# A change to a kernel

A Trainium2 kernel in raw Bass. Each change is traced through the code before it is run; then its result is given, and at the end why.

## The inputs

From the reference program:

~~~python
D_MODEL = 1024
BATCH = 1
SEQ = 1024
DEPTH = 2
DEC_BATCH = 8
DEC_SEQ = 4
PAST_LEN = 256
PAGE_SIZE = 128
N_MIXERS = 2
N_CONV_LAYERS = (DEPTH + 1) // 2
N_ATTN_LAYERS = DEPTH // 2
N_HEADS = 16
HEAD_DIM = D_MODEL // N_HEADS
CONV_WIDTH = 3
D_FF = 2816
Q_BLOCK = 128
NORM_EPS = 1e-6
SB_BIAS_MEAN = -6.0
kernel_name = "hybrid_shortconv_stickbreaking_convffn_step"
_drawn_inputs = setup_inputs
def setup_inputs(seed: int = 0) -> dict:
    key = jax.random.key(seed)
    ks = jax.random.split(key, 24)
    n_pages = PAST_LEN // PAGE_SIZE
    n_used = DEC_BATCH * n_pages
    n_pool = (5 * n_used + 3) // 4
    nrm = jax.random.normal
    f32 = jnp.float32
    d, w = D_MODEL, CONV_WIDTH
    perm = jax.random.permutation(ks[0], n_pool)[:n_used]
    page_table = perm.reshape(DEC_BATCH, n_pages).astype(jnp.int32)
    return {
        "x_prompt": nrm(ks[1], (BATCH, SEQ, d), f32),
        "x_sample": nrm(ks[2], (DEC_BATCH, DEC_SEQ, d), f32),
        "cache_k": nrm(ks[3], (N_ATTN_LAYERS, n_pool, PAGE_SIZE, N_HEADS, HEAD_DIM), f32),
        "cache_v": nrm(ks[4], (N_ATTN_LAYERS, n_pool, PAGE_SIZE, N_HEADS, HEAD_DIM), f32),
        "state_conv": nrm(ks[5], (N_CONV_LAYERS, DEC_BATCH, w - 1, d), f32),
        "state_ffn": nrm(ks[6], (DEPTH, DEC_BATCH, w - 1, D_FF), f32),
        "page_table": page_table,
        "norm_mix": 1.0 + 0.02 * nrm(ks[7], (DEPTH, d), f32),
        "norm_ffn": 1.0 + 0.02 * nrm(ks[8], (DEPTH, d), f32),
        "norm_final": 1.0 + 0.02 * nrm(ks[9], (d,), f32),
        "w_sc_in": nrm(ks[10], (N_CONV_LAYERS, d, 3 * d), f32) * d ** -0.5,
        "w_sc_dw": nrm(ks[11], (N_CONV_LAYERS, w, d), f32) * w ** -0.5,
        "w_sc_out": nrm(ks[12], (N_CONV_LAYERS, d, d), f32) * d ** -0.5,
        "w_qkv": nrm(ks[13], (N_ATTN_LAYERS, d, 3 * d), f32) * d ** -0.5,
        "w_o": nrm(ks[14], (N_ATTN_LAYERS, d, d), f32) * d ** -0.5,
        "sb_bias": SB_BIAS_MEAN + 0.5 * nrm(ks[19], (N_ATTN_LAYERS, N_HEADS), f32),
        "w_ffn_up": nrm(ks[15], (DEPTH, d, 2 * D_FF), f32) * d ** -0.5,
        "w_ffn_dw": nrm(ks[16], (DEPTH, w, D_FF), f32) * w ** -0.5,
        "b_ffn_dw": 0.01 * nrm(ks[17], (DEPTH, D_FF), f32),
        "w_ffn_down": nrm(ks[18], (DEPTH, D_FF, d), f32) * D_FF ** -0.5,
    }
def setup_inputs(seed=0):
    import zlib
    import numpy as np
    out = dict(_drawn_inputs(seed))
    spreads = {}
    factors = {'norm_final': 8.123,
     'sb_bias': 29.728,
     'b_ffn_dw': 8.0,
     'cache_k': 8.0,
     'cache_v': 8.0,
     'w_o': 8.0}
    for name, (base, spread) in spreads.items():
        noise = np.random.default_rng([zlib.crc32(name.encode()), seed]).standard_normal(out[name].shape)
        drawn = base * np.exp(spread * noise) if base else spread * noise
        out[name] = __import__('jax').numpy.asarray(drawn.astype(out[name].dtype))
    for name, factor in factors.items():
        out[name] = (out[name] * factor).astype(out[name].dtype)
    return out
~~~

## The kernel

This version passes the check below. Parts that the changes do not touch are left out, as marked.

~~~python
import concourse.bass as bass
from concourse import mybir
from contextlib import ExitStack
P = 128
D = 1024
KC = D // P
SEQ = 1024
NB, NT = 8, 4
NS = NB * NT
T = SEQ + NS
TJ = 3
TW = T // TJ
# ... lines 13 to 28 left out
RAW, SPLIT = 2, 3
UNROLL = RAW * SPLIT
# ... lines 31 to 33 left out
TRIP_FILLS = 4 + KC
FULL = {}
FREE = {}
def _count():
    full, free = [0, 0], [0, 0]
    def phase(name, full0, full1, free0=None, free1=None):
        FULL[name] = tuple(full)
        FREE[name] = tuple(free)
        full[0] += full0
        full[1] += full1
        free[0] += full0 if free0 is None else free0
        free[1] += full1 if free1 is None else free1
    phase("sc_in", N_SC_IN // 2 - 1, N_SC_IN // 2, N_SC_IN // 2, N_SC_IN // 2)
    phase("sc_out", KC // 2 - 1, KC // 2, KC // 2, KC // 2)
    phase("ffn0", (FFN_OUT - KC) // 2, (FFN_OUT - KC) // 2)
    phase("wo", KC // 2 - 1, KC // 2, KC // 2, KC // 2)
    phase("ffn1", (FFN_OUT - KC) // 2, (FFN_OUT - KC) // 2)
    phase("end", 0, 0)
_count()
M_SC, M_FFN = 0, (KC, KC + FC)
BLOCKS = TJ * KC
# ... lines 55 to 67 stand in the diff
MEANS_IN = ((16,), (14, 19))
# ... lines 69 to 75 stand in the diff
WIDTH = [P * (i + 1) for i in TILE]
WIDE = [i >= 4 for i in TILE]
N_WIDE = sum(WIDE)
CHUNKS = 3 * TJ
PER_HEAD = 2 * STEPS
PER_TURN = 2 * (STEPS + N_WIDE)
PER_SECOND = 2 * N_WIDE
PER_VALUES = STEPS + N_WIDE
# ... lines 84 to 102 left out
def build(nc, x_in, weights, taps_sc, taps_ffn, state_sc, state_ffn, gains, bias_heads, bias_rows,
# ... lines 104 to 109 left out
    with ctx:
# ... lines 111 to 129 left out
        h_hi = sb("h_hi", [P, KC, T], f32r)
        h_lo = sb("h_lo", [P, KC, T], f32r)
        h_end = top[0]
        raw = [sb(f"raw{n}", [P, D]) for n in range(RAW)]
        w_hi = [sb(f"w_hi{n}", [P, D], f32r) for n in range(SPLIT)]
        w_lo = [sb(f"w_lo{n}", [P, D], f32r) for n in range(SPLIT)]
        mean = sb("mean", [P, P])
# ... lines 137 to 161 left out
        total = sb("total", [P, T])
        c_gate = [sb(f"c_gate{n}", [P, T]) for n in range(2)]
        new_ffn = sb("new_ffn", [P, FC, (1 + NB) * (CW - 1)])
        rstd2 = total
        quad = sb("quad", [P, TW])
# ... lines 167 to 200 left out
        def result(s):
            return out[s][:, :, 0:TW]
# ... lines 203 to 205 left out
        def projected(n):
            return bank[n // 3][:, n % 3, 0:TW]
        def tokens(j):
            return slice(j * TW, (j + 1) * TW)
# ... lines 210 to 217 left out
        def square_of(nth, c):
            n = c % SQUARE_RING
            return (square + (c_gate if nth else y))[n // TJ][:, tokens(n % TJ)]
        def sem(name):
            return ctx.enter_context(nc.semaphore(name))
        raw_loaded = [sem(f"raw_loaded{n}") for n in range(RAW)]
        w_high = sem("w_high")
        w_split = sem("w_split")
# ... lines 226 to 231 stand in the diff
        x_loaded = [sem(f"x_loaded{f}") for f in range(KC)]
        x_rest = [[sem(f"x_rest{j}{g}") for g in range(2)] for j in range(1, TJ)]
        gain_loaded = sem("gain_loaded")
        squared_rstd = sem("squared_rstd")
        c_scaled = sem("c_scaled")
        y_scaled = sem("y_scaled")
        s_o_rows = sem("s_o_rows")
        s_o_turned = sem("s_o_turned")
# ... lines 240 to 243 left out
        quads = sem("quads")
        quad_copied = sem("quad_copied")
# ... lines 246 to 251 left out
        made = sem("made")
# ... lines 253 to 263 left out
        rstd_made = sem("rstd_made")
# ... lines 265 to 267 left out
        squared = sem("squared")
        summed = sem("summed")
        h_high = sem("h_high")
        h_ready = sem("h_ready")
# ... lines 272 to 317 left out
        def _(sp):
            def load_tile(n, slot):
                sp.wait_ge(w_split, n + 1)
                sp.dma_start(raw[slot][:, :], weights[ds(n, 1), :, :].rearrange("o p n -> p (o n)")).then_inc(raw_loaded[slot], 16)
            sp.sem_inc(w_split, RAW)
# ... lines 323 to 339 left out
            for n in range(2, UNROLL):
                load_tile(n, n % RAW)
# ... lines 342 to 345 left out
            early = T_WO + SPLIT + 1
            assert early % UNROLL == 0
            with sp.Fori(1, early // UNROLL) as i:
                for u in range(UNROLL):
                    load_tile(i * UNROLL + u, u % RAW)
# ... lines 351 to 379 left out
            with sp.Fori(0, rest // UNROLL) as i:
                for u in range(UNROLL):
                    load_tile(i * UNROLL + (early + u), u % RAW)
            for n in range(rest - rest % UNROLL, rest):
                load_tile(early + n, n % RAW)
            store_y(sp, 0)
        @block.gpsimd
        def _(pool):
            def split_tile(n, slot, ring, nth):
                pool.wait_ge(raw_loaded[slot], nth * 16)
                pool.wait_ge(w_used, n + 1)
                pool.sem_inc(split_begun, 1)
                nc.gpsimd.tensor_copy(w_hi[ring][:, :], raw[slot][:, :]).then_inc(w_high, 1)
                pool.wait_ge(w_high, n + 1)
                nc.gpsimd.tensor_tensor(w_lo[ring][:, :], raw[slot][:, :], w_hi[ring][:, :].bitcast(f32),
                                        ALU.subtract).then_inc(w_split, 1)
            pool.sem_inc(w_used, SPLIT - 1)
            pool.wait_ge(raw_loaded[0], 16)
            for half in range(2):
                cols = slice(half * D // 2, (half + 1) * D // 2)
                nc.gpsimd.tensor_copy(w_hi[0][:, cols], raw[0][:, cols]).then_inc(first_high, 1)
# ... lines 401 to 408 stand in the diff
            with pool.Fori(1, N_TILES // UNROLL) as i:
                for u in range(UNROLL):
                    split_tile(i * UNROLL + u, u % RAW, u % SPLIT, i * (UNROLL // RAW) + (u // RAW + 1))
            for n in range(N_TILES - N_TILES % UNROLL, N_TILES):
                split_tile(n, n % RAW, n % SPLIT, n // RAW + 1)
            for j in range(TJ - 1):
                pool.wait_ge(rstd_made, TJ * 4 + j + 1)
                for f in range(Y_BY_DVE[j], KC):
# ... lines 417 to 420 left out
        def _(pe):
            def three(o, w, c0, hi, lo, first, last, counts=False):
                mm = nc.tensor.matmul(o, w_hi[w][:, c0:c0 + P], hi, start=first, stop=False)
                if counts:
                    mm.then_inc(w_used, 1)
                nc.tensor.matmul(o, w_hi[w][:, c0:c0 + P], lo, start=False, stop=False)
                return nc.tensor.matmul(o, w_lo[w][:, c0:c0 + P], hi, start=False, stop=last)
            def mean_of(nth, j, n):
                pe.wait_ge(summed, summed_by(nth, j))
                nc.tensor.matmul(projected(n), mean[:, :], total[:, tokens(j)], start=True, stop=True).then_inc(mean_full, 1)
            def means(nth):
                for j in range(2):
                    mean_of(nth, j, 6 + j)
            def last_mean(nth):
                pe.wait_ge(root_made, TJ * nth + 1)
                mean_of(nth, 2, 6)
            def linear(tile, ring, s, fill, midway=None):
                pe.wait_ge(w_split, tile + (RAW + 1))
                pe.wait_ge(taken[s], fill + 1)
                for k in range(KC):
                    for j in range(TJ):
                        mm = three(out[s][:, j, 0:TW], ring, k * P, h_hi[:, k, tokens(j)],
                                   h_lo[:, k, tokens(j)], k == 0, k == KC - 1, k == j == 0)
                    if midway is not None:
# ... lines 445 to 463 stand in the diff
                for j in range(TJ):
                    for k in range(KC):
                        mm = three(out[s][:, j, 0:TW], tile % SPLIT, k * P, h_hi[:, k, tokens(j)],
                                   h_lo[:, k, tokens(j)], k == 0, k == KC - 1, k == j == 0)
                    mm.then_inc(block_full, 1)
            def tiles_of(name, tile0, h_base):
                for k in range(KC):
                    s = (k + 1) % 2
                    fill = FREE[name][s] + k // 2
                    if k == 0:
                        first_linear(tile0, s, fill, h_base)
                    elif k == KC - 1:
                        last_linear(tile0 + k, s, fill)
                    else:
                        linear(tile0 + k, (tile0 + k) % SPLIT, s, fill)
            def up(tile, ring0, k0, name, trip, h_base=None, norm=None):
                for n in range(4):
                    s = (k0 + n + 1) % 2
                    fill = trip * TRIP_FILLS + (FREE[name][s] + (k0 + n) // 2)
                    if n == 0 and h_base is not None:
                        first_linear(tile, s, fill, h_base)
                        means(norm)
                    else:
                        linear(tile + n, (ring0 + n) % SPLIT, s, fill,
                               (lambda k: k == 2 and last_mean(norm)) if n == 1 and norm is not None else None)
            def down(tile, ring0, k0, name, trip, slot, group, early_release):
# ... lines 490 to 493 left out
                for f, kk in order:
                    s = (k0 + f + 1) % 2
                    if f == 0:
                        pe.wait_ge(w_split, tile + (RAW + 1 + kk))
                        pe.wait_ge(a_ready, group * 2 + (3 + kk))
                    if kk == 0:
                        pe.wait_ge(taken[s], trip * TRIP_FILLS + (FREE[name][s] + (k0 + f) // 2 + 1))
                    for j in range(TJ):
                        mm = three(out[s][:, j, 0:TW], (ring0 + kk) % SPLIT, f * P,
                                   a_hi[:, slot, kk, j * TW:(j + 1) * TW],
                                   a_lo[:, slot, kk, j * TW:(j + 1) * TW], kk == 0, kk == 1,
                                   j == 0 and (f, kk) in (order[0], release))
                    if kk == 1:
                        mm.then_inc(full[s], 1)
            def last_down(tile, name_after, group, base, nth, mean_after):
                for kk in range(2):
                    pe.wait_ge(w_split, tile + (RAW + 1 + kk))
                    pe.wait_ge(a_ready, group * 2 + (3 + kk))
                for c in range(BLOCKS):
                    j, f = c // KC, c % KC
                    if c in (0, TJ):
                        s = RING_BANK[c] // TJ
                        pe.wait_ge(taken[s], FREE[name_after][s] + 1)
                    if c >= RING:
                        pe.wait_ge(block_taken, base + c - RING + 1)
                    for kk in range(2):
                        mm = three(projected(RING_BANK[c % RING]), (tile + kk) % SPLIT, f * P, a_hi[:, 0, kk, tokens(j)],
                                   a_lo[:, 0, kk, tokens(j)], kk == 0, kk == 1,
                                   (c, kk) in ((0, 0), (BLOCKS - 1, 1)))
                    mm.then_inc(block_full, 1)
                    if c in QUADS_IN[nth // 4]:
                        sum_four(nth, QUADS_IN[nth // 4].index(c))
                    if c in mean_after:
                        fold_mean(nth, mean_after.index(c))
# ... lines 528 to 540 stand in the diff
                name = f"ffn{layer}"
                t0 = (T_FFN0, T_FFN1)[layer]
                g0 = layer * PAIRS
                up(t0, t0, 0, name, 0, (H_FFN0, H_FFN1)[layer], (1, 3)[layer])
                for i in range(FFN_TRIPS):
                    for n in range(2):
                        r0 = t0 + 4 + 6 * n
                        k0 = 4 + (4 + KC) * n
                        up(i * 12 + r0, r0, k0, name, i)
                        down(i * 12 + (r0 + 4), r0 + 4, k0 + 4, name, i, n, i * 2 + (g0 + n), n == 1)
# ... lines 551 to 577 stand in the diff
            ffn(0)
            def scores(count, s, par):
                i, width = TILE[s], WIDTH[s]
                pe.wait_ge(keep_done, count(PER_HEAD, 2 * s + 2))
                for n0 in range(0, width, 512):
                    n1 = min(n0 + 512, width)
                    for h in range(2):
                        rows = slice(DH * h, DH * h + DH)
# ... lines 586 to 590 left out
            def project(count, n, bank_n, chunks=range(KC), h_base=None):
                w, j = n // TJ, n % TJ
                ring = (T_QKV + w) % SPLIT
                for k in chunks:
                    if k == 0 and j == 0:
                        pe.wait_ge(w_split, count(3, T_QKV + w + (RAW + 1)))
                    if h_base is not None:
                        pe.wait_ge(h_ready, h_base + j * KC + k + 1)
                    mm = three(projected(bank_n), ring, k * P, h_hi[:, k, j * TW:(j + 1) * TW],
                               h_lo[:, k, j * TW:(j + 1) * TW], k == 0, k == KC - 1, j == k == 0)
                    if k == KC - 1:
                        mm.then_inc(lin_full, 1)
            def turn(count, s, u):
                for h in range(2):
# ... lines 605 to 608 left out
                    elif s == 0:
                        pe.wait_ge(v_ready, count(2, 2))
                    elif WIDE[s - 1]:
# ... lines 612 to 614 left out
                    for b in blocks(s, u):
                        mm = nc.tensor.transpose(turned[h][:, (b - 4 * u) * P:(b - 4 * u + 1) * P],
                                                 beta[s % 2][h][:, b * P:(b + 1) * P], ident[:, :])
                    mm.then_inc(turn_done, 1)
            def turn_v(count):
                pe.wait_ge(lin_taken, count(CHUNKS, CHUNKS))
                pe.wait_ge(first_copied, count(PER_HEAD, FIRST_0))
                for b in range(QT):
                    mm = nc.tensor.transpose(turned[b // 4][:, b % 4 * P:(b % 4 + 1) * P],
                                             v_t[:, b * P:(b + 1) * P], ident[:, :])
                mm.then_inc(v_turned, 1)
            def values(count, s, u, new_values=False):
                i = TILE[s]
                if u == 0:
# ... lines 629 to 633 left out
                    elif s == 4:
# ... lines 635 to 638 left out
                for b in blocks(s, u):
                    for h in range(2):
                        cols = slice(DH * h, DH * h + DH)
                        mm = nc.tensor.matmul(attended[cols, i % 4 * P:(i % 4 + 1) * P], v_rows[:, b, cols],
                                              w[h][:, b - 4 * u, :], start=b == 0, stop=b == i)
                mm.then_inc(pv_done, 1)
            def attend(count, after, par):
                for s in range(STEPS):
# ... lines 647 to 653 left out
                    elif WIDE[s - 1]:
                        values(count, s - 1, 1)
                    ahead = {0: 6, STEPS - 1: KC}.get(s, 0)
# ... lines 657 to 671 left out
            for n in range(CHUNKS):
                if n < RING:
                    pe.wait_ge(block_taken, TAKEN_FFN0 + BLOCKS - RING + n + 1)
# ... lines 675 to 677 left out
                if n == 0:
                    fold_mean(2, 1)
                    sum_four(2, QUADS - 1)
                if n == 1:
                    fold_mean(2, 2)
# ... lines 683 to 687 left out
            def turn_new():
                pe.wait_ge(v_copied, KC)
                pe.wait_ge(att_out, 2 * (KC - 1) + OUT_0)
                for c in range(KC):
                    to = (sample_bank, attended)[c // 4]
                    mm = nc.tensor.transpose(to[0:NS, c % 4 * P:(c % 4 + 1) * P], v_s[:, c, :], ident[:, :])
                mm.then_inc(s_vturned, 1)
# ... lines 695 to 723 left out
            def sample_values(bp):
# ... lines 725 to 731 left out
                for page in range(PAGES):
                    for r in range(0, P, 32):
                        b, g = r // 64, r // 32 % 2
                        mm = nc.tensor.matmul(sample_bank[r:r + 32, :], w_ts[:, page, r:r + 32],
                                              page_v(2 * (bp % 2) + b, page)[:, g, :], start=False,
                                              stop=page == PAGES - 1, skip_group_check=True)
                mm.then_inc(s_full, 1)
            def sample_out(bp):
                pe.wait_ge(s_o_rows, bp + 1)
                for cc in range(KC // 2):
                    mm = nc.tensor.transpose(sample_bank[:, cc * P:(cc + 1) * P], o_rows[:, cc * P:(cc + 1) * P], ident[:, :])
                mm.then_inc(s_o_turned, 1)
            def attend_last(count):
                for s in range(STEPS):
# ... lines 746 to 751 left out
                    elif WIDE[s - 1]:
# ... lines 753 to 755 left out
                    elif s:
# ... lines 757 to 769 left out
            sum_four(4, QUADS - 1)
            fold_mean(4, 2)
        @block.scalar
        def _(act):
            def act_op(o, i, func=ACT.Copy, **kw):
                return nc.scalar.activation(o, i, func, **kw)
            act.dma_start(gain[:, :, :], gains).then_inc(gain_loaded, 16)
            for f in range(0, KC, 2):
                act.dma_start(x[:, f, tokens(0)], x_in[f, :, tokens(0)]).then_inc(x_loaded[f], 16)
            act.sem_inc(convolved, 2)
            def high(nth, f, j):
                act_op(h_hi[:, f, tokens(j)], x[:, f, tokens(j)], scale=gain[:, nth, f:f + 1]).then_inc(h_high, 1)
            def square_block(nth, f, j, nth_square):
                if nth_square >= 2:
                    act.wait_ge(summed, SUM_BASE[nth] + nth_square - 1)
# ... lines 785 to 794 stand in the diff
            def root(nth, j, n):
                act.wait_ge(mean_full, TJ * nth + j + 1)
                act_op(total[:, tokens(j)], projected(n), ACT.Sqrt, bias=eps[:, 0:1]).then_inc(root_made, 1)
            def roots(nth):
                for j in range(TJ):
                    root(nth, j, 6 + j % 2)
            def copy_gate(m):
                n, k = m % 2, 3 * m
                s = (k + 1) % 2
                act.wait_ge(convolved, m + 1)
                act.wait_ge(full[s], FULL["sc_in"][s] + k // 2 + 1)
                act_op(wide(c_gate[n][:, :]), result(s)).then_inc(taken[s], 1)
            def first_norm():
                act.preload_act_table(ACT.Sqrt)
                for j in range(TJ):
                    for f in range(KC):
                        act.wait_ge(x_loaded[f] if j == 0 else x_rest[j - 1][2 * f // KC], 16)
                        high(0, f, j)
                    if j == 1:
# ... lines 814 to 829 stand in the diff
                    s = (f + 1) % 2
                    act.wait_ge(taken[s], FREE[name][s] + f // 2 + 2)
                    if f >= 2:
                        act.wait_ge(summed, SUM_BASE[nth] + f - 1)
                    act_op(square[f % 2][:, :], x[:, f, :], ACT.Square).then_inc(squared, 1)
                for j in range(TJ):
                    act.wait_ge(block_full, base + j + 1)
                    for f in range(KC - 1):
# ... lines 838 to 842 left out
            def norm_of_ffn():
                act.preload_act_table(ACT.Sqrt)
                for c in range(BLOCKS):
                    act.wait_ge(block_taken, TAKEN_FFN0 + c + 1)
                    high(2, c % KC, c // KC)
                    square_in_ring(2, c)
                    if c in COPY_AT:
                        copy_sums(2, COPY_AT.index(c))
                    if c == ROOT_AT:
                        root(2, 0, MEAN_BANK)
                root(2, 1, MEAN_BANK)
                copy_sums(2, 2)
                root(2, 2, MEAN_BANK)
            def final_norm():
                act.preload_act_table(ACT.Sqrt)
                for c in range(BLOCKS):
                    j, f = c // KC, c % KC
                    act.wait_ge(block_taken, TAKEN_FFN1 + c + 1)
                    square_in_ring(4, c)
                    if f >= Y_BY_DVE[j]:
                        act_op(y_rows[:, f, tokens(j)], x[:, f, tokens(j)], scale=gain[:, 4, f:f + 1]).then_inc(y_gained, 1)
                    if c in FINAL_ROOT_AT:
                        root(4, FINAL_ROOT_AT.index(c), MEAN_BANK)
                    if c in FINAL_COPY_AT:
                        copy_sums(4, FINAL_COPY_AT.index(c))
                copy_sums(4, 2)
                root(4, 2, MEAN_BANK)
            def split_mixed(ready, begun=0):
                for j in range(TJ):
                    for f in range(begun if j == 0 else 0, KC):
                        ready(f, j)
                        act_op(h_hi[:, f, tokens(j)], mixed[:, f, tokens(j)]).then_inc(h_high, 1)
            def split_early(chunks):
                act.wait_ge(s_scored, NB // 2)
                for f in chunks:
                    act_op(h_hi[:, f, tokens(0)], mixed[:, f, tokens(0)]).then_inc(h_high, 1)
            def samples(m, par, states, kept):
                tokens = ext[par][:, CW - 1 + SEQ:CW - 1 + T].rearrange("p (b t) -> p b t", t=NT)
                act_op(smp[par][:, :, CW - 1:], tokens).then_inc(smp_full, 1)
                act_op(smp[par][:, :, 0:CW - 1], states).then_inc(smp_full, 1)
                act_op(kept[:, 0:CW - 1], ext[par][:, SEQ:SEQ + CW - 1]).then_inc(smp_full, 1)
                act_op(kept[:, CW - 1:].rearrange("p (b t) -> p b t", t=CW - 1),
                       tokens[:, :, NT - CW + 1:]).then_inc(smp_full, 1)
            def ffn_chunk(m, par, chunk, layer, k, trip, slot, group):
                name = f"ffn{layer}"
                s = (k + 1) % 2
                act.wait_ge(taken[s], trip * TRIP_FILLS + (FREE[name][s] + k // 2 + 2))
                samples(m, par, st_ffn[:, ds(chunk + layer * FC, 1), :, :].rearrange("p o b t -> p (o b) t"),
                        new_ffn[:, ds(chunk, 1), :].rearrange("p o t -> p (o t)"))
                act_op(bias_now[par][:, :], tap_ffn[:, ds(chunk + layer * FC, 1), CW:CW + 1].rearrange("p o t -> p (o t)")
# ... lines 893 to 895 left out
                act_op(y[par][:, :], y[par][:, :], ACT.Silu, bias=bias_now[par][:, :]).then_inc(silued, 1)
                s = (k + 2) % 2
                act.wait_ge(taken[s], trip * TRIP_FILLS + (FREE[name][s] + (k + 1) // 2 + 2))
                if par == 0 and group is not None:
                    act.wait_ge(taken[0], group)
                act_op(a_hi[:, slot, par, :], y[par][:, :]).then_inc(a_high, 1)
            def ffn(layer):
# ... lines 903 to 906 left out
                with act.Fori(0, FFN_TRIPS) as i:
                    for n in range(2):
                        k0 = (4 + KC) * n + 4
                        for p in range(2):
                            ffn_chunk(i * 4 + (m0 + 2 + 2 * n + p), p, i * 4 + (2 + 2 * n + p), layer,
                                      k0 + 2 * p, i, (n + 1) % 2, i * TRIP_FILLS + (FREE[name][0] + (k0 - 1) // 2 + 2))
# ... lines 913 to 915 left out
            act.wait_ge(made, 2)
# ... lines 917 to 919 left out
            act_op(bias_h[:, 1, :], bias_h[:, 0, :], scale=-1.0).then_inc(negated, 1)
            act_op(bias_r[:, 1:2], bias_r[:, 0:1], scale=-1.0).then_inc(negated, 1)
            for m in range(KC):
# ... lines 923 to 926 left out
                act.wait_ge(taken[s], FREE["sc_in"][s] + k // 2 + 2)
# ... lines 928 to 930 left out
            def mixed_ready(f, j):
                if f == 0:
                    act.wait_ge(block_full, B_SC_IN + j + 1)
                elif f == KC - 1:
                    act.wait_ge(mixed_made, j + 1)
            s = (3 * (KC - 2) + 2 + 1) % 2
            act.wait_ge(taken[s], FREE["sc_in"][s] + (3 * (KC - 2) + 2) // 2 + 2)
# ... lines 938 to 945 left out
            def new_tokens(count, dst, src, copied):
                act_op(dst[:, ds(count(1, 0), 1), :].rearrange("p o t -> p (o t)"), src[:, SEQ:T]).then_inc(copied, 1)
            def bias_of(count, par):
                act_op(bias_pair[par][:, :, :], bias_h[:, :, ds(count(2, 0), 2)]).then_inc(pair_bias_set, 1)
# ... lines 950 to 988 left out
            def take_attended(count, s, u, half):
                act.wait_ge(pv_done, count(PER_VALUES, values_done(s, u) + VALUES_0))
                act_op(mixed[:, ds(count(1, 0), 1), 512 * half:512 * half + 512].rearrange("p o t -> p (o t)"),
                       attended).then_inc(att_out, 1)
            def attend(count, after, par):
                for s in range(STEPS):
                    if s == 0:
                        store_v(count)
                    elif WIDE[s - 1]:
# ... lines 998 to 1000 left out
                    elif after is not None:
# ... lines 1002 to 1024 left out
            def copy_new():
                act.wait_ge(s_vturned, 1)
                for n, bank_n in enumerate((sample_bank, attended)):
                    act_op(v_new[:, 512 * n:512 * n + 512], bank_n[0:NS, :]).then_inc(s_vnew, 1)
            def sample_sigmoids(bp):
# ... lines 1030 to 1033 left out
                act_op(beta_s[:, :], z, ACT.Sigmoid, bias=bias_r[:, 0:1]).then_inc(s_beta, 1)
                act_op(keep_s[:, :], z, ACT.Sigmoid, scale=-1.0, bias=bias_r[:, 1:2]).then_inc(s_keep, 1)
            def sample_copy(bp):
# ... lines 1037 to 1039 left out
                act_op(w_ts[:, 0:PAGES, :].rearrange("p a b -> p (a b)"), sample_bank[:, 0:PAST])
                act_op(w_ts[0:NS, PAGES, :], sample_bank[0:NS, PAST:PAST + P]).then_inc(s_wt, 1)
            def sample_rows(bp):
# ... lines 1043 to 1045 left out
                act_op(o_rows[:, :], sample_bank).then_inc(s_o_rows, 1)
            def attend_last(count):
                for s in range(STEPS):
# ... lines 1049 to 1051 left out
                    elif WIDE[s - 1]:
# ... lines 1053 to 1072 left out
            def attended_all(f, j):
                if j == 0:
                    act.wait_ge(att_out, 2 * KC + OUT_0)
                elif f == 0 and j == 1:
                    act.wait_ge(s_full, NB // 2)
                elif f == 0:
# ... lines 1079 to 1089 left out
        def _(dve):
            V = nc.vector
            for s in range(2):
                dve.sem_inc(taken[s], 1)
            dve.sem_inc(scanned, 2)
            dve.sem_inc(keep_done, 2)
            dve.sem_inc(k_stored, 16)
            dve.sem_inc(k_copied, 1)
            dve.sem_inc(q_copied, 1)
            dve.sem_inc(turn_done, TURN_0)
            dve.sem_inc(pv_done, VALUES_0)
            dve.sem_inc(first_copied, FIRST_0)
            dve.sem_inc(att_out, OUT_0)
            dve.sem_inc(a_ready, 2)
            dve.sem_inc(weighed, 1)
            V.memset(mean[:, :], 1.0 / D).then_inc(made, 1)
            V.memset(eps[:, :], EPS).then_inc(made, 1)
            V.memset(fold[:, :], 1.0 / 32).then_inc(made, 1)
            for n in range(2):
                V.memset(ext[n][:, 0:CW - 1], 0.0).then_inc(made, 1)
            def low(nth, f, j):
                dve.wait_ge(h_high, H_BASE[nth] + KC * j + f + 1)
                V.scalar_tensor_tensor(h_lo[:, f, tokens(j)], x[:, f, tokens(j)], gain[:, nth, f:f + 1],
                                       h_hi[:, f, tokens(j)].bitcast(f32), ALU.mult, ALU.subtract).then_inc(h_ready, 1)
            def sum_block(nth, f, j, nth_sum):
                dve.wait_ge(squared, SQ_BASE[nth] + nth_sum + 1)
                if f == 0:
                    V.tensor_copy(total[:, tokens(j)], square[0][:, tokens(j)]).then_inc(summed, 1)
                else:
                    dve.wait_ge(summed, SUM_BASE[nth] + nth_sum)
                    V.tensor_tensor(total[:, tokens(j)], total[:, tokens(j)], square[f % 2][:, tokens(j)],
                                    ALU.add).then_inc(summed, 1)
            def invert(nth, j):
                dve.wait_ge(root_made, TJ * nth + j + 1)
                V.reciprocal(rstd[:, tokens(j)], total[:, tokens(j)]).then_inc(rstd_made, 1)
            def invert_all(nth):
                for j in range(TJ):
                    invert(nth, j)
                dve.wait_ge(rstd_made, TJ * (nth + 1))
            H_BASE = {0: H_SC_IN, 1: H_FFN0, 2: H_QKV, 3: H_FFN1}
            def first_norm():
# ... lines 1131 to 1137 stand in the diff
                    n = SUM_BASE[nth] + f
                    dve.wait_ge(squared, SQ_BASE[nth] + f + 1)
                    if f == 0:
                        V.tensor_copy(total[:, :], square[0][:, :]).then_inc(summed, 1)
                    else:
                        dve.wait_ge(summed, n)
                        V.tensor_tensor(total[:, :], total[:, :], square[f % 2][:, :], ALU.add).then_inc(summed, 1)
                f, added = KC - 1, TJ * (nth // 2)
                s = (f + 1) % 2
                for j in range(TJ):
                    dve.wait_ge(block_full, base + j + 1)
                    V.tensor_tensor(x[:, f, tokens(j)], x[:, f, tokens(j)], out[s][:, j, 0:TW], ALU.add).then_inc(x_added, 1)
# ... lines 1150 to 1154 left out
                dve.sem_inc(taken[s], 1)
                invert_all(nth)
            def add_block(base, c):
                j, f = c // KC, c % KC
                dve.wait_ge(block_full, base + c + 1)
                V.tensor_tensor(x[:, f, tokens(j)], x[:, f, tokens(j)], projected(RING_BANK[c % RING]), ALU.add).then_inc(block_taken, 1)
            def norm_of_ffn():
                for c in range(BLOCKS + 1):
                    if c < BLOCKS:
# ... lines 1164 to 1166 left out
            def final_norm():
                for c in range(BLOCKS):
                    add_block(B_FFN1, c)
                    if c in FINAL_ROOT_AT:
                        invert(4, FINAL_ROOT_AT.index(c))
                for j in range(1, TJ):
                    if j == TJ - 1:
                        invert(4, j)
                    dve.wait_ge(rstd_made, TJ * 4 + j + 1)
# ... lines 1176 to 1178 left out
            def split_mixed(h_base, j, chunks=range(KC)):
                for f in chunks:
                    dve.wait_ge(h_high, h_base + KC * j + f + 1)
                    V.tensor_tensor(h_lo[:, f, tokens(j)], mixed[:, f, tokens(j)], h_hi[:, f, tokens(j)].bitcast(f32),
                                    ALU.subtract).then_inc(h_ready, 1)
            def conv(m, par, tap):
# ... lines 1185 to 1189 left out
                for n in range(1, CW):
                    dve.wait_ge(tapped, m * 4 + (2 * n - 1))
                    main = V.scalar_tensor_tensor(o[:, 0:SEQ], e[:, n:n + SEQ], tap(n), o[:, 0:SEQ], ALU.mult, ALU.add)
# ... lines 1193 to 1197 left out
                    last = V.scalar_tensor_tensor(r, q[:, :, n:n + NT], tap(n), r, ALU.mult, ALU.add)
# ... lines 1199 to 1201 left out
            def ffn_chunk(m, par, chunk, layer, k, trip, slot, between=None):
# ... lines 1203 to 1205 left out
                dve.wait_ge(full[s], trip * TRIP_FILLS + (FULL[name][s] + k // 2 + 1))
                V.tensor_tensor(wide(ext[par][:, CW - 1:]), result(s), wide(rstd[:, :]), ALU.mult).then_inc(taken[s], 1)
                dve.wait_ge(taken[s], trip * TRIP_FILLS + (FREE[name][s] + k // 2 + 2))
# ... lines 1209 to 1214 left out
                dve.wait_ge(full[s], trip * TRIP_FILLS + (FULL[name][s] + (k + 1) // 2 + 1))
                yy = wide(y[par][:, :])
                V.tensor_tensor(yy, yy, result(s), ALU.mult).then_inc(taken[s], 1)
# ... lines 1218 to 1220 left out
                V.tensor_tensor(a_lo[:, slot, par, :], y[par][:, :], a_hi[:, slot, par, :].bitcast(f32),
                                ALU.subtract).then_inc(a_ready, 1)
            def add_x(f, name, k, trip):
                s = (k + 1) % 2
                dve.wait_ge(full[s], trip * TRIP_FILLS + (FULL[name][s] + k // 2 + 1))
                xx = x[:, f, :].rearrange("p (a b) -> p a b", a=TJ)
                V.tensor_tensor(xx, xx, result(s), ALU.add).then_inc(taken[s], 1)
# ... lines 1228 to 1246 left out
            dve.wait_ge(made, 5)
            V.tensor_tensor(rstd2[:, :], rstd[:, :], rstd[:, :], ALU.mult).then_inc(squared_rstd, 1)
            dve.wait_ge(squared_rstd, 1)
            def sc_in_chunk(i, n, last=False):
# ... lines 1251 to 1255 left out
                dve.wait_ge(taken[gate], i * 3 + (FREE["sc_in"][gate] + (k - 1) // 2 + 2))
                V.tensor_tensor(c_gate[n][:, :], c_gate[n][:, :], rstd2[:, :], ALU.mult).then_inc(c_scaled, 1)
                dve.wait_ge(c_scaled, m + 1)
                dve.wait_ge(full[s], i * 3 + (FULL["sc_in"][s] + k // 2 + 1))
                V.tensor_tensor(wide(ext[n][:, CW - 1:]), wide(c_gate[n][:, :]), result(s), ALU.mult).then_inc(taken[s], 1)
                dve.wait_ge(taken[s], i * 3 + (FREE["sc_in"][s] + k // 2 + 2))
# ... lines 1262 to 1267 left out
                if last:
                    for j in range(TJ):
                        dve.wait_ge(block_full, B_SC_IN + j + 1)
                        V.tensor_tensor(mixed[:, m, tokens(j)], y[n][:, tokens(j)], out[s][:, j, 0:TW],
# ... lines 1272 to 1274 left out
                    dve.sem_inc(taken[s], 1)
                else:
                    dve.wait_ge(full[s], i * 3 + (FULL["sc_in"][s] + k // 2 + 1))
                    V.tensor_tensor(mixed[:, ds(m, 1), :].rearrange("p o (a b) -> p (o a) b", a=TJ),
                                    wide(y[n][:, :]), result(s), ALU.mult).then_inc(taken[s], 1)
# ... lines 1280 to 1287 left out
            def take(count, n, par, reuse):
# ... lines 1289 to 1303 left out
                else:
                    dst = k_t[par] if n < TJ else v_t
                    V.tensor_tensor(dst[:, block], projected(bank_n), rstd[:, block], ALU.mult).then_inc(lin_taken, 1)
# ... lines 1307 to 1339 left out
            dve.wait_ge(rstd_made, TJ * 2 + 2)
# ... lines 1341 to 1343 left out
            dve.wait_ge(rstd_made, TJ * 3)
# ... lines 1345 to 1384 left out
            def attend_last(count):
                V.memset(q_rows[:, :], 0.0).then_inc(made, 1)
                for s in range(STEPS):
                    bp = s // 2
                    if s == 0:
                        copy_v(count)
                        dve.wait_ge(made, 6)
# ... lines 1392 to 1410 left out
            for n in range(2):
                V.memset(ext[n][:, 0:CW - 1], 0.0).then_inc(made, 1)
            dve.wait_ge(made, 8)
# ... lines 1414 to 1417 left out
def kernel(**inputs):
# ... lines 1419 to 1430 left out
    tokens = np.concatenate([a["x_prompt"].reshape(SEQ, D), a["x_sample"].reshape(NS, D)])
    chunks = np.arange(KC)
    sc_in = tiles(a["w_sc_in"][0], np.stack([KC + chunks, 2 * KC + chunks, chunks], 1).ravel())
# ... lines 1434 to 1498 left out
~~~

## The check

Each version is built for the chip and then run in the instruction-level simulator with its race detector on. The run must end, and the outputs must be finite and agree with the reference within bounds. A version can fail by a data race, a semaphore race, a deadlock, NaN or inf, wrong values, a read of memory that it has not written, or a refusal by the build. The simulator fills memory that was never written with NaN and refuses most reads of bytes that still belong to an earlier tile.

## Change 1, to the kernel above

~~~diff
--- before.py
+++ after.py
@@ -55,13 +55,14 @@
 H_SC_IN, H_SC_OUT, H_FFN0, H_QKV, H_WO, H_FFN1 = (BLOCKS * n for n in range(6))
 SQUARES = (BLOCKS, KC - 1 + TJ, BLOCKS, KC - 1 + TJ, BLOCKS)
 SQ_BASE = [sum(SQUARES[:n]) for n in range(len(SQUARES))]
-SUMS = (0, KC - 1 + TJ, 0, KC - 1 + TJ, 0)
+SUMS = (TJ * (KC - 1), KC - 1 + TJ, 0, KC - 1 + TJ, 0)
 SUM_BASE = [sum(SUMS[:n]) for n in range(len(SUMS))]
 QUADS = BLOCKS // 4
 SQUARE_RING = 4 * TJ
 B_SC_IN, B_SC_OUT, B_FFN0, B_WO, B_FFN1 = 0, TJ, 2 * TJ, 2 * TJ + BLOCKS, 3 * TJ + BLOCKS
 TAKEN_FFN0, TAKEN_FFN1 = 0, BLOCKS
 RING, QUAD_BANK, MEAN_BANK = 6, 6, 7
+WARM = 9
 RING_BANK = [3, 4, 5, 0, 1, 2]
 FIRST_BANK = RING_BANK + [0, 1, 2]
 QUADS_IN = ((6, 10, 14, 18, 22), (6, 10, 14, 17, 22))
@@ -69,7 +70,11 @@
 COPY_AT, ROOT_AT = (12, 20), 17
 FINAL_COPY_AT, FINAL_ROOT_AT = (12, 17), (15, 20)
 def summed_by(nth, j):
-    return SUM_BASE[nth] + (KC * (j + 1) if SUMS[nth] == BLOCKS else KC - 1 + j + 1)
+    return SUM_BASE[nth] + ((KC - 1) * (j + 1) if nth == 0 else KC - 1 + j + 1)
+def adds(c):
+    return (KC - 1) * (c // KC) + c % KC
+def quad_base(nth):
+    return nth // 2 - 1
 QT = SEQ // P
 STEPS = QT
 TILE = [QT - 1 - s for s in range(STEPS)]
@@ -226,6 +231,7 @@
         first_high = sem("first_high")
         first_half = sem("first_half")
         second_high = sem("second_high")
+        second_low = sem("second_low")
         w_used = sem("w_used")
         full = [sem("full0"), sem("full1")]
         taken = [sem("taken0"), sem("taken1")]
@@ -401,8 +407,8 @@
                 pool.wait_ge(first_high, half + 1)
                 nc.gpsimd.tensor_tensor(w_lo[0][:, cols], raw[0][:, cols], w_hi[0][:, cols].bitcast(f32),
                                         ALU.subtract).then_inc(w_split if half else first_half, 1)
-            pool.wait_ge(second_high, 1)
-            nc.gpsimd.tensor_tensor(w_lo[1][:, :], raw[1][:, :], w_hi[1][:, :].bitcast(f32), ALU.subtract).then_inc(w_split, 1)
+            pool.wait_ge(second_low, 1)
+            pool.sem_inc(w_split, 1)
             pool.sem_inc(w_high, 2)
             for n in range(2, UNROLL):
                 split_tile(n, n % RAW, n % SPLIT, n // RAW + 1)
@@ -445,19 +451,54 @@
                         midway(k)
                 mm.then_inc(full[s], 1)
             def first_linear(tile, s, fill, h_base):
-                if tile:
-                    pe.wait_ge(w_split, tile + (RAW + 1))
-                else:
-                    pe.wait_ge(first_half, 1)
+                pe.wait_ge(w_split, tile + (RAW + 1))
                 pe.wait_ge(taken[s], fill + 1)
                 for j in range(TJ):
                     for k in range(KC):
-                        if tile == 0 and j == 0 and k == KC // 2:
-                            pe.wait_ge(w_split, RAW + 1)
                         pe.wait_ge(h_ready, h_base + j * KC + k + 1)
                         mm = three(out[s][:, j, 0:TW], tile % SPLIT, k * P, h_hi[:, k, tokens(j)],
                                    h_lo[:, k, tokens(j)], k == 0, k == KC - 1, k == j == 0)
                 mm.then_inc(full[s], 1)
+            def opening_tile():
+                pe.wait_ge(taken[1], FREE["sc_in"][1] + 1)
+                for j in range(TJ):
+                    for k in range(KC + 1):
+                        o = out[1][:, j, 0:TW]
+                        if k < KC:
+                            if j == 0 and k % (KC // 2) == 0:
+                                pe.wait_ge(first_high, k // (KC // 2) + 1)
+                            pe.wait_ge(h_high, j * KC + k + 1)
+                            mm = nc.tensor.matmul(o, w_hi[0][:, k * P:k * P + P], h_hi[:, k, tokens(j)], start=k == 0, stop=False)
+                            if j == k == 0:
+                                mm.then_inc(w_used, 1)
+                        if k:
+                            c0 = (k - 1) * P
+                            pe.wait_ge(h_ready, j * KC + k)
+                            nc.tensor.matmul(o, w_hi[0][:, c0:c0 + P], h_lo[:, k - 1, tokens(j)], start=False, stop=False)
+                            if j == 0 and k == 1:
+                                pe.wait_ge(first_half, 1)
+                            if j == 0 and k == KC // 2 + 1:
+                                pe.wait_ge(w_split, RAW + 1)
+                            mm = nc.tensor.matmul(o, w_lo[0][:, c0:c0 + P], h_hi[:, k - 1, tokens(j)], start=False, stop=k == KC)
+                mm.then_inc(full[1], 1)
+            def second_tile():
+                pe.wait_ge(second_high, 1)
+                pe.wait_ge(taken[0], FREE["sc_in"][0] + 1)
+                for j in range(TJ):
+                    mm = nc.tensor.matmul(out[0][:, j, 0:TW], w_hi[1][:, 0:P], h_hi[:, 0, tokens(j)], start=True, stop=False)
+                    if j == 0:
+                        mm.then_inc(w_used, 1)
+                    nc.tensor.matmul(out[0][:, j, 0:TW], w_hi[1][:, 0:P], h_lo[:, 0, tokens(j)], start=False, stop=False)
+                pe.wait_ge(second_low, 1)
+                for j in range(TJ):
+                    nc.tensor.matmul(out[0][:, j, 0:TW], w_lo[1][:, 0:P], h_hi[:, 0, tokens(j)], start=False, stop=False)
+                for k in range(1, KC):
+                    for j in range(TJ):
+                        mm = three(out[0][:, j, 0:TW], 1, k * P, h_hi[:, k, tokens(j)],
+                                   h_lo[:, k, tokens(j)], False, k == KC - 1)
+                    if k in (1, 4):
+                        mean_of(0, (1, 4).index(k), 6 + (1, 4).index(k))
+                mm.then_inc(full[0], 1)
             def last_linear(tile, s, fill):
                 pe.wait_ge(w_split, tile + (RAW + 1))
                 pe.wait_ge(taken[s], fill + 1)
@@ -528,13 +569,13 @@
             def sum_four(nth, n):
                 pe.wait_ge(squared, SQ_BASE[nth] + 4 * n + 4)
                 if n % 2 == 0 and n:
-                    pe.wait_ge(quad_copied, TJ * (nth // 2) + n // 2)
+                    pe.wait_ge(quad_copied, TJ * quad_base(nth) + n // 2)
                 for g in range(4):
                     mm = nc.tensor.matmul(projected(QUAD_BANK)[32 * g:32 * g + 32, :], mean[:, 0:32], square_of(nth, 4 * n + g),
                                           start=n % 2 == 0, stop=n % 2 == 1, skip_group_check=True)
                 mm.then_inc(quads, 1)
             def fold_mean(nth, j):
-                pe.wait_ge(quad_copied, TJ * (nth // 2) + j + 1)
+                pe.wait_ge(quad_copied, TJ * quad_base(nth) + j + 1)
                 pe.wait_ge(root_made, TJ * nth + j)
                 nc.tensor.matmul(projected(MEAN_BANK), fold[:, :], quad[:, :], start=True, stop=True).then_inc(mean_full, 1)
             def ffn(layer):
@@ -551,27 +592,22 @@
                 last = 4 + 6 * (PAIRS - 1)
                 last_down(t0 + last, ("wo", "end")[layer], g0 + PAIRS - 1, (TAKEN_FFN0, TAKEN_FFN1)[layer], (2, 4)[layer],
                           MEANS_IN[layer])
+            pe.wait_ge(made, 1)
+            for n in range(WARM):
+                nc.tensor.matmul(projected(MEAN_BANK)[:, 0:P], mean[:, :], mean[:, :], start=True, stop=True)
             pe.wait_ge(made, 3)
-            def first_sums(k):
-                if k in (1, 3, 5, 6, 7):
-                    sum_four(0, (1, 3, 5, 6, 7).index(k))
-                if k == 6:
-                    fold_mean(0, 0)
-            def first_means(k):
-                if k == 1:
-                    sum_four(0, QUADS - 1)
-                if k in (0, 3):
-                    fold_mean(0, (0, 3).index(k) + 1)
             def sc_in(trip):
                 for n in range(6):
                     s = (n + 1) % 2
                     tile, fill = trip * 6 + n, trip * 3 + (FREE["sc_in"][s] + n // 2)
                     if tile == 0:
-                        first_linear(tile, s, fill, H_SC_IN)
+                        opening_tile()
+                    elif tile == 1:
+                        second_tile()
                     elif tile == N_SC_IN - 1:
                         last_linear(tile, s, fill)
                     else:
-                        linear(tile, n % SPLIT, s, fill, {1: first_sums, 2: first_means}.get(tile))
+                        linear(tile, n % SPLIT, s, fill, (lambda k: k == 1 and last_mean(0)) if tile == 2 else None)
             for i in range(KC // 2):
                 sc_in(i)
             tiles_of("sc_out", T_SC_OUT, H_SC_OUT)
@@ -785,10 +821,10 @@
                 act_op(square[f % 2][:, tokens(j)], x[:, f, tokens(j)], ACT.Square).then_inc(squared, 1)
             def square_in_ring(nth, c):
                 if c >= SQUARE_RING:
-                    act.wait_ge(quads, QUADS * (nth // 2) + (c - SQUARE_RING) // 4 + 1)
+                    act.wait_ge(quads, QUADS * quad_base(nth) + (c - SQUARE_RING) // 4 + 1)
                 act_op(square_of(nth, c), x[:, c % KC, tokens(c // KC)], ACT.Square).then_inc(squared, 1)
             def copy_sums(nth, j):
-                act.wait_ge(quads, QUADS * (nth // 2) + 2 * (j + 1))
+                act.wait_ge(quads, QUADS * quad_base(nth) + 2 * (j + 1))
                 if j:
                     act.wait_ge(mean_full, TJ * nth + j)
                 act_op(quad[:, :], projected(QUAD_BANK)).then_inc(quad_copied, 1)
@@ -814,16 +850,20 @@
                         act.wait_ge(raw_loaded[1], 16)
                         act_op(w_hi[1][:, :], raw[1][:, :]).then_inc(second_high, 1)
                 for c in range(BLOCKS):
-                    square_in_ring(0, c)
-                    if c in (9, 19):
-                        copy_sums(0, c // 10)
+                    j, f = c // KC, c % KC
+                    if f == 0:
+                        to = total[:, tokens(j)]
+                    else:
+                        if c >= SQUARE_RING:
+                            act.wait_ge(summed, adds(c - SQUARE_RING))
+                        to = square_of(0, c)
+                    act_op(to, x[:, f, tokens(j)], ACT.Square).then_inc(squared, 1)
                     if c == SQUARE_RING - 1:
                         copy_gate(0)
-                    if c == 15:
-                        root(0, 0, MEAN_BANK)
-                root(0, 1, MEAN_BANK)
-                copy_sums(0, 2)
-                root(0, 2, MEAN_BANK)
+                    if c == 2 * KC + 1:
+                        root(0, 0, 6)
+                root(0, 1, 7)
+                root(0, 2, 6)
             def norm_of_projection(nth, name, base):
                 act.preload_act_table(ACT.Sqrt)
                 for f in range(KC - 1):
@@ -1131,7 +1171,19 @@
                 for j in range(TJ):
                     for f in range(KC):
                         low(0, f, j)
-                invert_all(0)
+                dve.wait_ge(second_high, 1)
+                V.tensor_tensor(w_lo[1][:, :], raw[1][:, :], w_hi[1][:, :].bitcast(f32), ALU.subtract).then_inc(second_low, 1)
+                for c in range(BLOCKS):
+                    j, f = c // KC, c % KC
+                    dve.wait_ge(squared, c + 1)
+                    if f:
+                        dve.wait_ge(summed, adds(c) - 1)
+                        V.tensor_tensor(total[:, tokens(j)], total[:, tokens(j)], square_of(0, c), ALU.add).then_inc(summed, 1)
+                    if c == 2 * KC + 3:
+                        invert(0, 0)
+                invert(0, 1)
+                invert(0, 2)
+                dve.wait_ge(rstd_made, TJ)
             def norm_of_projection(nth, name, base):
                 for f in range(KC - 1):
                     add_x(f, name, f, 0)
~~~

### Trace

1. Diff inventory, in order.
- Constants: SUMS[0] 0→21; WARM=9; `summed_by` altered; `adds` and `quad_base` new.
- New semaphore `second_low`.
- Pool: tile 1's `w_lo[1]` subtract is replaced by a wait on `second_low` and `sem_inc(w_split, 1)`.
- PE: `first_linear` loses its tile 0 branches; `opening_tile` (out[1]) and `second_tile` (out[0], banks 6 and 7) are new; quad counts are rebased; there are nine warm-up matmuls into bank 7; the norm 0 quad sums are removed.
- ACT: quad waits are rebased; squares go to `total` for f=0, otherwise to the ring; roots use banks 6, 7, 6.
- DVE: it makes `w_lo[1]`, then adds squares into `total` and inverts.

2. Counts. SUM_BASE is (0, 21, 31, 31, 41). Norm 0 makes 7 adds for each of three j, which is 21. `summed_by(0,j)` gives 7, 14, 21, and `summed_by(1,0)` = 21+8 = 29. Norm 1 adds 10, so norm 3 starts at 31. `quad_base(2)` = 0 and `quad_base(4)` = 1, and norm 0 no longer raises `quads` or `quad_copied`. `mean_full` still gets three from norm 0, through `mean_of`, so TJ*nth stays right. These close.

3. Warm-up. `pe.wait_ge(made, 1)` is met by the first memset, that of `mean`. Is bank 7 shared with anything live? Its next writer is `mean_of(0,1,7)` on the same PE queue with start=True, and its first reader is `root(0,1,7)` after `mean_full` 2. No other engine touches it before that.

4. `opening_tile`. For k=0, `first_high` 1 covers columns 0:512, that is chunks 0 to 3; at k=4 it waits for 2. `h_high` waits are j*8+k+1. The low product of chunk k-1 waits `h_ready` j*8+k. `w_lo[0]` is covered by `first_half` at k=1 and by `w_split` 4 at k=5, just before chunk 4 is read. At k=8 only chunk 7's two trailing products run, and stop is set there. start is set once per j, each j in its own bank. `w_used` is raised once.

5. `second_tile`. `w_hi[1]` waits `second_high`, and `w_lo[1]` waits `second_low`. Each of the three banks is started at k=0, accumulated, and stopped at k=7. All `h_hi`/`h_lo` blocks are complete, since tile 0 waited `h_ready` 24. The missing `w_split` 5 wait is covered by `second_low`. `w_used` is again raised once, so tile 4's overwrite of ring 1 waits for 5 = 2+3, meaning tile 2 has begun and tile 1 is over.

6. The moved subtract. DVE waits `second_high` before reading `w_hi[1]`; that increment also followed `raw_loaded[1]`. Operands are SBUF tensors of [P, D] from partition 0, the same forms Pool used, so they are legal on VectorE. `raw[1]` is reloaded by tile 4, which waits `w_split` 5. Pool gives its part of that only after `second_low`, so both reads of `raw[1]` are over.

7. Can `sem_inc(w_split, 1)` stand in for the half 1 subtract? SP gives 3; value 4 is meant to be Pool's second half of `w_lo[0]`. The increment follows that subtract in Pool's stream, but no wait on the subtract stands between. The Trainium skill's PSUM page says a sequencer-only increment may fire while an earlier engine instruction is still in flight. The wait on `second_low` does not settle it logically: that comes from DVE and ACT, not from Pool. In time it comes after 24 highs, 24 lows and a 1024-column subtract, while half 1 covers 512 columns and starts once tile 0 is loaded. A real inversion is therefore remote. A detector that counted the bare increment as unordered would name a semaphore race here; if it follows Pool's program order, 4 then 5 is a single ordered chain. This stays an open risk.

8. ACT squares. c=0, 8, 16 go to `total`. c=13 reuses slot 1 and waits `summed` adds(1)=1. c=12 waits adds(0)=0; its slot 0 was never used, since c=0 went to `total`. c=20 waits 7; slot 8 was likewise unused. c=23 waits adds(11)=10, which is c=11's own add. The ring is `square` and `y`, while `copy_gate(0)` writes `c_gate[0]`, so no bytes meet.

9. DVE sums. c=1 waits `squared` 2, so `total` from c=0 and the square are both written. c=9 waits `summed` 7, c=23 waits 20: each add waits for its predecessor, so same-engine reads are fenced. `rstd2`, which aliases `total`, is written only after `rstd_made` 3, and thus after all roots and inversions.

10. Cycles. ACT at c=11 waits `full[1]` 1; tile 0 needs highs, lows and Pool's first tile only, all independent of squares. At c=17 root 0 waits `mean_full` 1: PE's mean after k=1 needs `summed` 7, and ACT has issued well past c=7. DVE's inversion at c=19 waits `root_made` 1; its adds for c=17 and 18 need `squared` 19, and ACT reaches c=18 after root 0. Mean 1 needs 14, the add of c=15, before that point.

11. Last mean. Tile 2 needs `taken[1]` 2, from `copy_gate(0)`, and `w_split` 6. Tile 2's load waits only for 3, which SP gave; Pool's split follows `second_low`. At k=1 the mean waits `root_made` 1, freeing bank 6, and `summed` 21. DVE reaches 21 after inversion 0, without needing means 1 or 2. Roots 1 and 2 then follow. No ring forms.

12. Removed waits: `first_linear` for tile 0 is now in `opening_tile`; its other callers use later tiles. Pool's `second_high` wait is implied by `second_low`. Space does not grow in the printed hunks.

13. Weighing. Everything traced closes except the ordering of Pool's bare increment against its preceding subtract. The riskiest new data access, DVE's write of `w_lo[1]`, is closed by `pe.wait_ge(second_low, 1)`. The forecast is a pass, with a semaphore race on `w_split` as the main alternative.

Verdict before the run: it passes the check (chance of passing: 66 in 100).

### Result

The version failed with a semaphore race.

~~~text
SemaphoreRace: Pool (I-566) increments semaphore 103:w_split from 3 to 4 and is not ordered after PE (I-749)'s wait for it >= 3, which can be met by Pool (I-564) (incremented it to 3) and also by this update: on hardware the wait may pass after either.
~~~

## Trying a fix

Step 7 found this fault. Pool I-564 is the half 1 subtract (2 to 3, as `RAW` is 2), I-566 the bare `sem_inc`, and PE I-749 `opening_tile`'s wait for 3. Pool must await the subtract's count first; no other added increment is bare.

~~~diff
--- before.py
+++ after.py
@@ -409,4 +409,5 @@
                                         ALU.subtract).then_inc(w_split if half else first_half, 1)
             pool.wait_ge(second_low, 1)
+            pool.wait_ge(w_split, RAW + 1)
             pool.sem_inc(w_split, 1)
             pool.sem_inc(w_high, 2)
~~~

The new wait needs SP's 2 and the subtract's 1, so the increment to 4 comes after every increment that a wait for 3 counts. That also protects SP's reload of `raw[0]` for tile 2. Both sources precede it without needing Pool's 4, so no ring forms and no count changes. The remaining risk is a second fault in the moved norm 0 sums or left-out lines, hidden by this early stop; the printed counts close. Chance of passing: 85 in 100.

The patched version passed the check.

The run confirms that the added wait removes the reported race and that no second fault shows in the simulator; the patched version was not run on a chip. It cures the fault: the bare increment to 4 now follows the subtract's completion. The subtract for tile 1 stays on DVE, and no part of the change is given up. The same wait on DVE ahead of that subtract would also order it, through `second_low`.

## Why change 1 failed

The rule that decides the case is on the Trainium skill's PSUM page: a sequencer-only increment can fire while an earlier engine instruction is in flight. The wait on `second_low` does not help, since neither DVE's chain nor ACT's waits for Pool's subtract, nor for anything that PE does after its own wait for 3. So the bare increment is ordered neither after the increments that this wait counts nor after the wait.

The old code was protected because its second increment rode on a Pool `tensor_tensor`. Those run in FIFO order and count at completion.

On a chip an early increment would let PE read unfinished `w_lo[0]`, and let tile 2's load, which also waits for 3, overwrite `raw[0]`. The pages support that hazard; whether the timing ever allows it is not run, so harm is unclear.

The trace in hindsight. Step 7 reached the place and the rule, then let it go: "A real inversion is therefore remote", and "if it follows Pool's program order". It leaned on durations and on program order, though it had just cited the page that denies completion order to a bare increment. It had even noted that the wait on `second_low` does not settle the order, which was enough to decide the case.

Its numbers were also wrong: "SP gives 3" should be 2, so the pair is 3 then 4, not 4 then 5. The same slip runs on. Step 4's `w_split` 4 is 3, and in the failing version that wait does not cover the second half of `w_lo[0]` as step 4 says, because the bare increment can meet it. Step 5's missing wait is 4. In step 6 `raw[1]` is reloaded by tile 3, which waits for 4. In step 11 tile 2 needs 5, and its load's wait for 3 is not met by SP but is meant to be met by Pool's subtract. That last correction exposes a second consumer of the racing value: the reload of `raw[0]`.

To carry over. When a counted engine instruction is replaced by a bare `sem_inc` on the same semaphore, take each wait for a count that the bare increment could help to meet too early. Check that the bare increment is ordered after the increments which that wait is meant to count, or after the wait itself; its place behind an engine instruction in the same stream and expected durations do not give that order.
